# A change to a kernel

A Trainium2 kernel in raw Bass. Each change is traced through the code before it is run; then its result is given, and at the end why.

## The inputs

From the reference program:

~~~python
D_MODEL = 1024
BATCH = 1
SEQ = 512
DEPTH = 1
DEC_BATCH = 8
DEC_SEQ = 4
PAST_LEN = 256
PAGE_SIZE = 128
RET_HEADS = 4
RET_DK = 128
RET_DV = 128
RET_WIDTH = RET_HEADS * RET_DV
RET_CHUNK = 128
MOBA_HEADS = 8
MOBA_DH = 64
MOBA_WIDTH = MOBA_HEADS * MOBA_DH
MOBA_BLOCK = 256
MOBA_TOPK = 3
MOBA_QBLOCK = 128
N_GROUPS = 4
EXPERTS_PER_GROUP = 8
N_EXPERTS = N_GROUPS * EXPERTS_PER_GROUP
EXPERT_TOPK = 2
EXPERT_HIDDEN = 128
ALPHA = (2 * DEPTH) ** 0.25
BETA = (8 * DEPTH) ** -0.25
LN_EPS = 1e-5
W_IN = 4 * RET_WIDTH + 3 * MOBA_WIDTH + 2 * D_MODEL
kernel_name = "hybrid_retention_moba_hmoe_step"
F32 = jnp.float32
~~~

The reference program's inputs, by name, type and shape:

~~~text
x_prompt: float32 [1, 512, 1024]
x_sample: float32 [8, 4, 1024]
cache_k: float32 [1, 20, 128, 8, 64]
cache_v: float32 [1, 20, 128, 8, 64]
state_ret: float32 [1, 8, 4, 128, 128]
page_table: int32 [8, 2]
w_in: float32 [1, 1024, 5632]
b_merge: float32 [1, 2048]
gn_g: float32 [1, 512]
w_br_ret: float32 [1, 512, 1024]
w_br_moba: float32 [1, 512, 1024]
w_out: float32 [1, 1024, 1024]
ln1_g: float32 [1, 1024]
ln1_b: float32 [1, 1024]
w_router_group: float32 [1, 1024, 4]
b_router_group: float32 [1, 4]
w_router_expert: float32 [1, 4, 1024, 8]
b_router_expert: float32 [1, 4, 8]
w_exp_gate: float32 [1, 32, 1024, 128]
w_exp_up: float32 [1, 32, 1024, 128]
w_exp_down: float32 [1, 32, 128, 1024]
ln2_g: float32 [1, 1024]
ln2_b: float32 [1, 1024]
~~~

## The kernel

This version passes the check below. Parts that the changes do not touch are left out, as marked.

~~~python
from contextlib import ExitStack
import numpy as np
import concourse.bass as bass
from concourse import mybir
F32 = mybir.dt.float32
F32R = mybir.dt.float32r
I32 = mybir.dt.int32
U32 = mybir.dt.uint32
ALU = mybir.AluOpType
ACT = mybir.ActivationFunctionType
AX = mybir.AxisListType.X
P = 128
D = 1024
KD = D // P
NP, NS = 512, 32
T = NP + NS
HALF = T // 2
TT = NP // P + 1
SB, SL = 8, 4
PAST, PAGE = 256, 128
NPG = PAST // PAGE
RH, MH, DH = 4, 8, 64
G = 512
NE, NG, EPG = 32, 4, 8
CAP = 64
PAIRS = NE // 2
SLOTS = 11
OVT = (2 * T) // CAP + 1
OVP = (OVT + 1) // 2
COLS = PAIRS + OVP
EVEN = COLS + COLS % 2
EMPTY = 2048
ROWS = 2 * T + COLS
ALPHA = 2.0 ** 0.25
EPS = 1e-5
# ... lines 36 to 45 stand in the diff
CO = {}
_o = 0
for _n, _w in _CW:
    CO[_n] = (_o, _w)
    _o += _w
NCONST = _o
def constants():
    c = np.zeros((P, NCONST), np.float64)
    def put(name, rows, val):
        o, w = CO[name]
        c[:rows, o:o + w] = np.asarray(val, np.float64).reshape(rows, w)
    p = np.arange(P)
    put("ident", P, np.eye(P))
    put("before", P, (p[:, None] < p[None, :]))
    put("ones", P, np.ones((P, P)))
    put("iota", P, np.tile(p, (P, 1)))
    d = np.arange(512)[None, :] - 384 - p[:, None]
    put("dist", P, np.where(d <= 0, d, -BIG))
# ... lines 64 to 70 stand in the diff
    dt = (j[None, :] - j[:, None])
    put("sdecay", NS, np.stack([np.where(same & (dt >= 0), ks * np.exp(g * np.maximum(dt, 0)), 0) for g in lg], 1))
    put("qdec_s", P, np.tile(np.stack([np.exp(g * (j % SL + 1)) for g in lg], 0)[None], (P, 1, 1)))
    put("kdec_s", NS, np.stack([ks * np.exp(g * (SL - 1 - j % SL)) for g in lg], 1))
    put("bcol", P, np.tile((np.arange(SB)[:, None] == j[None, :] // SL)[None], (P, 1, 1)))
    put("brow", P, np.tile(j[:, None] // SL == np.arange(SB)[None, :], (RH, 1)))
    hp = np.arange(4)[None, :, None] * 2 + (p[:, None, None] // DH)
    put("headmask", P, (hp == np.arange(MH)[None, None, :]))
    s_of, h_of, q_of = p // NS, p % NS // SL, p % SL
    slope = np.array(SLOPES)[h_of]
    past = slope[:, None] * (np.arange(PAST)[None, :] - (PAST + q_of)[:, None])
    new = [np.where((j[None, :] // SL == 4 * g + s_of[:, None]) & (q_of[:, None] >= j[None, :] % SL),
                    slope[:, None] * (j[None, :] % SL - q_of[:, None]), -BIG) for g in range(2)]
    put("sbias", P, np.concatenate([new[0], past, new[1]], 1))
    put("own", P, h_of[:, None] == np.arange(MH)[None, :])
    put("fold", P, (s_of * SL + q_of)[:, None] == np.arange(4 * SL)[None, :])
    put("fold2", P, p[:, None] % CAP == np.arange(CAP)[None, :])
    put("i4", P, np.tile(np.arange(NG), (P, 1)))
    put("i8", P, np.tile(np.arange(EPG), (P, 1)))
    put("e64", P, np.tile(CAP * np.arange(NE), (P, 1)))
    tok = p[:, None] + P * np.arange(TT)[None, :]
    put("tokid", P, np.stack([np.where(tok < T, tok + c_ * T - EMPTY, 0) for c_ in range(2)], 1))
    put("valid", P, tok < T)
    put("iv", P, np.tile(np.arange(OVT), (P, 1)))
    put("eps", P, np.full((P, 1), EPS))
# ... lines 96 to 98 left out
        self.eng, self.sem, self.n = eng, sem, 0
# ... lines 100 to 107 left out
def hybrid_step(nc, xT_d, x_d, w_tiles, w_out_d, w_router, b_router, b_merge, gn_g, ln1_g, ln1_b, ln2_g, ln2_b,
# ... lines 109 to 111 left out
    with ExitStack() as ctx:
        def sb(name, shape, dt=F32):
            return ctx.enter_context(nc.sbuf_tensor(name, shape, dt))
        def sem(name):
            return ctx.enter_context(nc.semaphore(name))
        OM, TM = 0, 2560
        XT = TM + 5 * 2560
        FM = XT + KD * T
        RING = 5120
        EW = 3 * D
        ARENA = RING + 8 * EW
        WO = RING
        assert FM + 16 * T <= ARENA and WO + 10 * D <= XT
        def under(pad, tensors):
            with ExitStack() as here:
                if pad:
                    here.enter_context(nc.sbuf_tensor(f"pad_{tensors[0][0]}", [P, pad], F32))
                return [here.enter_context(nc.sbuf_tensor(n, shape, F32R)) for n, shape in tensors]
        w_hi1, w_lo1 = under(0, [("w_hi1", [P, D]), ("w_lo1", [P, D])])
        o_r, = under(FM, [("o_parts", [P, 16, T])])
        M_LO, R_LO, M_HI, R_HI = 0, 4, 8, 12
        m_lo, = under(XT, [("merged_lo", [P, KD, T])])
        wo_early, = under(WO, [("w_out_early", [P, 5, 2, D])])
        arena = sb("arena", [P, ARENA])
        def tile3(base, a, b, rows=P):
            return arena[0:rows, base:base + a * b].rearrange("p (a b) -> p a b", a=a)
# ... lines 138 to 140 left out
        fm = tile3(FM, 16, T)
        rk_t, rv_t, rg_t, mv_t = (tm[:, g] for g in (RK, RV, RG, MV))
        x_tm = tile3(0, TT, D)
        def expert(s):
            if s >= 8:
                return (cst[:, P:P + EW], scratch[:, 2048:2048 + EW],
                        w_ring[:, :, :].rearrange("p a n -> p (a n)")[:, 0:EW])[s - 8]
            at = RING + (s + 5) % 8 * EW
# ... lines 149 to 154 stand in the diff
        work = sb("work", [P, 2 * KD * T])
        def wo_part(k, lo):
            return wo_early[:, k, lo, :] if k < 5 else wo_late[:, k - 5, lo, :]
        def wo_raw(k):
            return arena[:, WO + (2 * k + 1) * D:WO + (2 * k + 2) * D] if k < 5 else work[:, (2 * k - 9) * D:(2 * k - 8) * D]
# ... lines 160 to 162 left out
        xgT = work[:, 2048:4096].rearrange("p (u k t) -> p u k t", u=2, k=KD)
        yo = work[:, 4352:6400].rearrange("p (u n) -> p u n", u=2)
        sg = work[:, 6400:6656].rearrange("p (u n) -> p u n", u=2)
        hid = work[:, 6656:6912].rearrange("p (u n) -> p u n", u=2)
        hidT = work[:, 6912:7168].rearrange("p (u n) -> p u n", u=2)
        picked = arena[:, RING:RING + 8 * D].rearrange("p (t g n) -> p t g n", t=4, g=2)
        dg = work[:, 8192:8704].rearrange("p (g t n) -> p g t n", g=2, t=4)
        w_ring = sb("w_ring", [P, 4, D])
        xg = [work[:, 0:1024], work[:, 1024:2048], w_ring[:, 3, :], work[:, 7168:8192]]
        cst = sb("cst", [P, NCONST])
        wr = sb("wr", [P, KD, NG + NE])
        br = sb("br", [P, NG + NE])
        bm = sb("bm", [P, 16])
        w_hi0, w_lo0 = under(3072, [("w_hi0", [P, D]), ("w_lo0", [P, D])])
        w_hi, w_lo = [w_hi0, w_hi1], [w_lo0, w_lo1]
        scratch = sb("scratch", [P, 5120])
        small = sb("small", [P, 2, 9])
        lg_m = scratch[:, 0:2560].rearrange("p (u n) -> p u n", u=2)
        sd = scratch[:, 2560:3584].rearrange("p (u n) -> p u n", u=2)
        past_st = cst[:, CO["room"][0]:CO["room"][0] + 6 * P].rearrange("p (u c v) -> p u c v", u=2, c=3)
        qbd = scratch[:, 3840:4864].rearrange("p (c q) -> p c q", c=4)
        qds = scratch[:, 4864:4992].rearrange("p (h q) -> p h q", h=RH)
        sds = scratch[:, 4992:5120].rearrange("p (h q) -> p h q", h=RH)
# ... lines 186 to 189 left out
        qm = w_ring[:, 3, 512:1024].rearrange("p (s h q) -> p s h q", s=4, h=RH)
# ... lines 191 to 194 left out
        lg_s = sb("lg_s", [P, NS + PAST])
# ... lines 196 to 198 left out
        gng = arena[:, 2048:2048 + G]
# ... lines 200 to 205 left out
        rtr = work[:, 4096:6400]
        logs = work[:, 6700:6700 + TT * 36].rearrange("p (t n) -> p t n", t=TT)
        nmax, ssum = small[:, 0, 0:8], small[:, 1, 0:8]
        nmax_s, ssum_s = small[:, 0, 8:9], small[:, 1, 8:9]
        gstat = sb("gstat", [P, RH * 4 + 1, 6])
        gmv = sb("gmv", [P, RH * 4 + 1, 2])
        gstd = sb("gstd", [P, RH * 4 + 1])
        lst = sb("lst", [P, 2, 2, 6])
        lmv = sb("lmv", [P, 2, 2])
        lsd = sb("lsd", [P, 2 * TT])
# ... lines 216 to 225 stand in the diff
        pt_i = sb("pt_i", [1, SB * NPG], I32)
        ps = ctx.enter_context(nc.psum_tensor("ps", [P, 8, 512], F32))
        def C(name, rows=P):
            o, w = CO[name]
            return cst[0:rows, o:o + w]
        ident = C("ident")
# ... lines 232 to 236 left out
        s_cst = sem("constants_loaded")
# ... lines 238 to 245 left out
        s_proj = sem("proj_done")
        s_pev = sem("proj_evacuated")
# ... lines 248 to 250 left out
        s_kst = sem("k_stored")
        s_out = sem("outputs_stored")
        s_hi = sem("weights_high_parts")
        s_xs = sem("x_piece_split")
# ... lines 255 to 261 stand in the diff
        s_ohm = sem("moba_high_parts")
        s_olo = sem("branch_low_parts")
        s_spl = sem("gate_and_branch_weights_split")
        s_tile = sem("gate_and_branch_tiles_done")
# ... lines 266 to 307 left out
        s_tri = sem("rank_matrices_ready")
# ... lines 309 to 312 left out
        s_idx = sem("slot_tokens_ready")
# ... lines 314 to 334 left out
        s_yg = [sem(f"rows_loaded{t}") for t in range(TT)]
# ... lines 336 to 407 left out
        def _(sp):
# ... lines 409 to 429 left out
            sp.dma_start(cst[:, P:NCONST], const_d[:, P:NCONST]).then_inc(s_cst, 16)
# ... lines 431 to 446 left out
            sp.dma_start(kp, tm[:, MK, 0:4, :]).then_inc(s_kst, 16)
            sp.dma_start(ks_, tm[0:NS, MK, 4, :]).then_inc(s_kst, 16)
            sp.wait_ge(s_trd, 2 + 20)
            sp.dma_start(vp, tm[:, MV, 0:4, :]).then_inc(s_out, 16)
            sp.dma_start(vs_, tm[0:NS, MV, 4, :]).then_inc(s_out, 16)
# ... lines 452 to 507 left out
            sp.dma_start(x_tm[:, 0:4, :], x_d[0:NP].rearrange("(t p) n -> p t n", p=P)).then_inc(s_x, 16)
            sp.dma_start(x_tm[0:NS, 4, :], x_d[NP:T]).then_inc(s_x, 16)
# ... lines 510 to 513 left out
            def load_parts(s, rows):
                sp.dma_start(expert(s)[:, 0:GU], rows[:, 0:GU]).then_inc(s_e[s], 16)
                sp.dma_start(expert(s)[:, GU:EW], rows[:, GU:EW]).then_inc(s_ed[s], 16)
# ... lines 517 to 520 left out
            for t in range(TT):
                sp.wait_ge(s_x1, t + 1)
                rows = P if t < 4 else NS
                sp.dma_start(x1_d[t * P:t * P + rows], x_tm[0:rows, t, :]).then_inc(s_x1s, 16)
# ... lines 525 to 549 left out
                        sp.dma_start(expert(s), experts_d[bass.ds(e, 1)].rearrange("o p n -> (o p) n")
                                     ).then_inc(s_ovw, 16)
            for u in range(2):
                sp.wait_ge(s_ys[u], 16 * PAIRS // 2)
# ... lines 554 to 566 stand in the diff
            sp.wait_ge(s_finl, 1)
            sp.dma_start(y_sample.rearrange("b l n -> (b l) n"), x_tm[0:NS, 4, :]).then_inc(s_out, 16)
            sp.wait_ge(s_sto, 32)
            sp.wait_ge(s_x1s, 16 * TT)
# ... lines 571 to 574 left out
        def _(pe):
            mm = nc.tensor.matmul
            def tr(out, in_, rows):
                return nc.tensor.transpose(out, in_, ident[0:rows, 0:rows])
# ... lines 579 to 583 left out
            def project_split(b, bank, half, x_hi, x_lo, first=False):
                for k in range(KD):
                    if first and k % (KD // XQ) == 0:
                        pe.wait_ge(s_xs, k // (KD // XQ) + 1)
                    m = split_products(ps[:, bank, 0:HALF], b, k, x_hi, x_lo, k,
                                       slice(half * HALF, (half + 1) * HALF), k == 0, k == KD - 1)
# ... lines 590 to 592 left out
            def group(i, token_major):
                for j in range(4):
                    n = 4 * i + j
                    pe.wait_ge(s_sp, n + 1)
                    pe.wait_ge(s_pev, n + 1)
                    project_split(j % 2, 2 * (j % 2), 0, xa_hi, xa_lo, first=j == 0 and token_major)
                    project_split(j % 2, 2 * (j % 2) + 1, 1, xa_hi, xa_lo).then_inc(s_proj, 1)
# ... lines 600 to 604 left out
            def turn(n, j):
                pe.wait_ge(s_pev, n + 3)
# ... lines 607 to 611 left out
                tr(ps[0:NS, b + 1, 0:P], stage[:, j % 2, NP:T], P).then_inc(s_tr, 1)
# ... lines 613 to 616 left out
            pe.wait_ge(s_pev, 30)
            pe.wait_ge(s_trd, 22)
            pe.wait_ge(s_fmc, 10)
            pe.wait_ge(s_cst, 16)
            def scores(jb):
# ... lines 622 to 625 left out
                if jb[0] == "inner":
                    for h in range(RH):
                        m = mm(ps[0:NS, b, h * NS:(h + 1) * NS], fm[:, 4 * FM_OF[RK] + h, NP:T],
                               fm[:, 4 * FM_OF[RQ] + h, NP:T], start=True, stop=True)
                elif jb[0] == "moba":
                    _, p, u, qb = jb
                    rows = slice(u * DH, (u + 1) * DH)
                    m = mm(ps[:, b, 0:P * (qb + 1)], fm[rows, 4 * FM_OF[MQ] + p, qb * P:(qb + 1) * P],
# ... lines 634 to 640 stand in the diff
                               start=True, stop=True)
                elif jb[0] == "samp":
                    g = jb[1]
                    new, past = new_past(g)
# ... lines 645 to 650 left out
                    for c in range(4):
                        m = mm(ps[:, b, new], qbd[:, c, 4 * g * NS:4 * (g + 1) * NS],
                               fm[:, 4 * FM_OF[MK] + c, NP:T], start=c == 0, stop=c == 3, skip_group_check=True)
                else:
                    _, g, h = jb
                    rows = slice(h * NS, (h + 1) * NS)
# ... lines 657 to 659 left out
                    m = mm(ps[:, b, :], kd4[rows, :], vm[rows, :, :].rearrange("p s v -> p (s v)"),
# ... lines 661 to 847 left out
            pe.wait_ge(s_tri, 1)
            before, ones = earlier[:, 0:P], earlier[:, P:2 * P]
# ... lines 850 to 896 left out
            pe.wait_ge(s_idx, 1)
# ... lines 898 to 928 left out
            for t in range(TT):
                if t == 4:
                    pe.wait_ge(s_cen, 1)
                pe.wait_ge(s_yg[t], 32)
                for half in range(2):
# ... lines 934 to 937 left out
                    for g in range(2):
                        m = mm(ps[g * CAP:(g + 1) * CAP, 2 * t + half, :], dg[:, g, t], picked[:, t, g, cols],
# ... lines 940 to 942 left out
        def _(act):
            A = nc.scalar.activation
# ... lines 945 to 953 left out
            act.sem_inc(s_pev, 2)
            def to_stage(i, copied):
                for j in range(4):
                    n = 4 * i + j
                    act.wait_ge(s_proj, n + 1)
# ... lines 959 to 961 left out
                    A(stage[:, j % 2].rearrange("p (h c) -> p h c", h=2), ps[:, 2 * (j % 2):2 * (j % 2) + 2, 0:HALF],
                      ACT.Identity).then_inc(s_pev, 1)
            with act.Fori(0, 2) as i:
                to_stage(i, True)
            act.wait_ge(s_fmc, 10)
            with act.Fori(2, 5) as i:
                to_stage(i, False)
# ... lines 969 to 980 stand in the diff
                if p == 0:
                    act.wait_ge(s_sp, 27)
                else:
                    act.wait_ge(s_su, used(("moba", p - 1, 1, 3)))
                for u in range(2):
                    m = A(bt[:, u], C("dist"), ACT.Identity, scale=SLOPES[2 * p + u])
                m.then_inc(s_bt, 1)
            def probs(jb):
                act.wait_ge(s_su, used(jb))
                if jb[0] == "moba":
                    _, p, u, qb = jb
                    l, at = logit(u, qb), 4 * u + qb
                    A(l, l, ACT.Exp, bias=nmax[:, at:at + 1], scale=-1.0, accum_out=ssum[:, at:at + 1]).then_inc(s_exp, 1)
                else:
                    A(lg_s[:], lg_s[:], ACT.Exp, bias=nmax_s, scale=-1.0, accum_out=ssum_s).then_inc(s_exp, 1)
            def copy_probs(jb):
                act.wait_ge(s_t, turns_done(jb))
                b = t_bank(T_IDX[jb])
                if jb[0] == "moba":
                    _, p, u, kb = jb
                    if p > 0:
                        act.wait_ge(s_o, done("pv", p - 1))
                    A(probs_t(u, kb), ps[:, b, 0:NP - kb * P], ACT.Identity).then_inc(s_tu, 1)
                else:
                    if jb[1] > 0:
                        act.wait_ge(s_o, done("sampv", 0))
                    A(pt_n[:, 0:2, :].rearrange("p k q -> p (k q)"), ps[:, b, 0:2 * P], ACT.Identity)
                    A(pt_n[0:NS, 2, :], ps[0:NS, b, 2 * P:3 * P], ACT.Identity).then_inc(s_tu, 1)
            biases(0)
            for kind, jb in ORDER:
# ... lines 1011 to 1016 left out
                elif kind == "O" and jb[0] == "pv":
                    act.wait_ge(s_o, O_IDX[jb] + 1)
                    A(o_r[:, M_HI + jb[1], 0:NP], ps[:, o_bank(jb), :], ACT.Identity).then_inc(s_ohm, 1)
                elif kind == "O" and jb == ("sel", 1):
                    act.wait_ge(s_ou, done("sel", 1))
                    act.wait_ge(s_qs, 1)
                    A(o_r[:, M_HI:M_HI + 4, NP:T], oTs, ACT.Identity).then_inc(s_otc, 1)
                elif (kind, jb) == ("N", ("std",)):
                    act.wait_ge(s_gst, 1)
                    A(gstd[:], gmv[:, :, 1], ACT.Sqrt, bias=C("eps")).then_inc(s_gsq, 1)
            def gate_values(m):
# ... lines 1028 to 1032 left out
                A(gate_s[:, n % 2, u].rearrange("p (h c) -> p h c", h=2), ps[:, 2 * u:2 * u + 2, 0:HALF], ACT.Sigmoid,
                  bias=bm[:, 8 * u + n:8 * u + n + 1]).then_inc(s_cgs, 1)
            for t in range(TT):
                act.wait_ge(s_ot, t + 1)
                b = t_bank(nT + t)
                cols = slice(t * P, (t + 1) * P) if t < 4 else slice(NP, T)
                r = P if t < 4 else NS
                A(o_r[:, R_HI:R_HI + 4, cols], ps[:, b, 0:4 * r].rearrange("p (c n) -> p c n", c=4), ACT.Identity
# ... lines 1041 to 1047 stand in the diff
            def merged_high(t, k0=0, k1=KD):
                r = P if t < 4 else NS
                if t >= 2:
                    act.wait_ge(s_y, t - 1)
                A(m_hi[:, t % 2, k0:k1, 0:r], merged[:, k0:k1, t * P:t * P + r], ACT.Identity).then_inc(s_mh, 1)
# ... lines 1053 to 1064 left out
            def std(n, r):
                act.wait_ge(s_var, n + 1)
                A(lsd[0:r, n:n + 1], lmv[0:r, n % 2, 1:2], ACT.Sqrt, bias=C("eps", r)).then_inc(s_std, 1)
            for t in range(TT):
# ... lines 1069 to 1071 left out
                std(t, r)
                act.wait_ge(s_x1t, t + 1)
                act.wait_ge(s_lg, t)
                for q in range(2):
# ... lines 1076 to 1081 stand in the diff
            A(dm, dm, ACT.Exp).then_inc(s_gexp, 1)
            def copy_tokens(n, u):
                act.wait_ge(s_xt, n + 1)
                if not isinstance(n, int):
                    act.wait_ge(s_gu, n)
                for q in range(2):
                    m = A(xgT[:, u, 4 * q:4 * q + 4, :], ps[:, q, :].rearrange("p (c n) -> p c n", c=4), ACT.Identity)
                m.then_inc(s_xc, 1)
            def silu(n, u):
                act.wait_ge(s_gu, n + 2)
                A(sg[:, u], ps[:, 2 + u, 0:P], ACT.Silu).then_inc(s_sl, 1)
            def copy_hidden(n, u):
                act.wait_ge(s_ht, n + 1)
                A(hidT[:, u], ps[:, 2 + u, 2 * P:3 * P], ACT.Identity).then_inc(s_hc, 1)
# ... lines 1096 to 1105 left out
            A(yo[:, 1, 512:1024], ps[:, 7, :], ACT.Identity).then_inc(s_yl, 1)
# ... lines 1107 to 1113 left out
            for t in range(TT):
                std(TT + t, P if t < 4 else NS)
                if t < 4:
                    act.wait_ge(s_cen, t + 1)
                    act.wait_ge(s_rs, t + 1)
                    A(x_tm[:, t, :], x_tm[:, t, :], ACT.Identity, scale=lsd[:, TT + t:TT + t + 1]).then_inc(s_nrm, 1)
        @block.gpsimd
        def _(pool):
            pv = nc.gpsimd
# ... lines 1123 to 1126 left out
            with pool.Fori(0, 2) as i:
                for j in range(4):
                    n = 4 * i + j
                    pool.wait_ge(s_pev, n + 3)
                    pv.tensor_copy(fm[:, bass.ds(n, 1), :].rearrange("p o n -> p (o n)"), stage[:, j % 2]
                                   ).then_inc(s_fmc, 1)
            pool.wait_ge(s_cst, 16)
            pool.wait_ge(s_trd, 2 + 8)
            for h in range(RH):
                k = rk_t[:, 0:4, h * P:(h + 1) * P]
                pv.tensor_tensor(k, k, C("kdec").rearrange("p (h t) -> p h t", h=RH)[:, h, :].unsqueeze(2)
                                 .to_broadcast([P, 4, P]), ALU.mult)
                m = pv.tensor_scalar(rk_t[0:NS, 4, h * P:(h + 1) * P], rk_t[0:NS, 4, h * P:(h + 1) * P],
                                     C("kdec_s", NS)[:, h:h + 1], None, ALU.mult)
# ... lines 1141 to 1143 left out
            pv.tensor_tensor(rg_t[:, 0:4, :], rg_t[:, 0:4, :], gng.unsqueeze(1).to_broadcast([P, 4, G]), ALU.mult)
            pv.tensor_tensor(rg_t[0:NS, 4, :], rg_t[0:NS, 4, :], gng[0:NS], ALU.mult).then_inc(s_rg, 1)
            pool.wait_ge(s_rg, 1)
            pool.wait_ge(s_pev, 30)
            ch.link(pv.tensor_tensor(qds, fm[:, 4 * FM_OF[RQ]:4 * FM_OF[RQ] + 4, NP:T],
                                     C("qdec_s").rearrange("p (h q) -> p h q", h=RH), ALU.mult))
            for c in range(4):
                m = pv.tensor_tensor(qbd[:, c].rearrange("p (s h q) -> p s h q", s=SB, h=MH),
                                     fm[:, 4 * FM_OF[MQ] + c, NP:T].rearrange("p (s q) -> p s q", s=SB)
                                     .unsqueeze(2).to_broadcast([P, SB, MH, SL]),
                                     C("headmask").rearrange("p (c h) -> p c h", c=4)[:, c].unsqueeze(1).unsqueeze(3)
                                     .to_broadcast([P, SB, MH, SL]), ALU.mult)
            m.then_inc(s_qs, 1)
            def mask_samples(g):
                bcol = C("bcol").rearrange("p (b q) -> p b q", b=SB)
                for s in range(4):
                    m = pv.tensor_tensor(qm[:, s], qds, bcol[:, 4 * g + s:4 * g + s + 1, :].to_broadcast([P, RH, NS]),
                                         ALU.mult)
                m.then_inc(s_qm, 1)
                pv.tensor_tensor(vm, rv4.unsqueeze(1).to_broadcast([P, 4, P]),
                                 C("brow")[:, 4 * g:4 * g + 4].unsqueeze(2).to_broadcast([P, 4, P]), ALU.mult
                                 ).then_inc(s_vm, 1)
# ... lines 1166 to 1176 stand in the diff
            pool.wait_ge(s_x1s, 16 * TT)
            pool.wait_ge(s_idx, 1)
            def gather(dst, at, done):
                pv.indirect_dma_start(dst, None, x1_d, bass.IndirectOffsetOnAxis(at.bitcast(U32), 0),
                                      bounds_check=T - 1, oob_is_err=False).then_inc(done, 16)
            def scatter(at, src, done):
                pv.indirect_dma_start(rows_d, bass.IndirectOffsetOnAxis(at.bitcast(U32), 0), src, None,
# ... lines 1184 to 1189 left out
            for n in range(PAIRS + 1):
                if n >= 4:
                    pool.wait_ge(s_xt, n - 3)
                gather(xg[n % 4], idx_i[:, n:n + 1], s_gx[n % 4])
# ... lines 1194 to 1201 left out
            with pool.If(nov > 0):
                with pool.Fori(0, nov) as i:
# ... lines 1204 to 1207 left out
                    pv.tensor_tensor(idle[:], C("eps"), C("eps"), ALU.add).then_inc(s_idle, 1)
# ... lines 1209 to 1211 left out
                    pv.tensor_tensor(idle[:], C("eps"), C("eps"), ALU.add).then_inc(s_idle, 1)
# ... lines 1213 to 1215 left out
                    pv.tensor_tensor(idle[:], C("eps"), C("eps"), ALU.add).then_inc(s_ovd, 1)
            for t in range(TT - 1):
                pool.wait_ge(s_nrm, t + 1)
                pv.tensor_tensor(x_tm[:, t, :], x_tm[:, t, :], ln_b, ALU.add).then_inc(s_fin, 1)
        @block.vector
        def _(dve):
# ... lines 1222 to 1228 left out
            def split_weights(b, j, loaded, split_before, done):
# ... lines 1230 to 1232 left out
                v.tensor_tensor(w_lo[b][:], w_ring[:, j, :], w_hi[b][:].bitcast(F32), ALU.subtract).then_inc(done, 1)
            split_weights(0, 0, 16, 0, s_sp)
            for q in range(XQ):
# ... lines 1236 to 1238 left out
                v.tensor_tensor(xa_lo[:, k, :], xT[:, k, :], xa_hi[:, k, :].bitcast(F32), ALU.subtract
                                ).then_inc(s_xs, 1)
            split_weights(1, 1, 16, 1, s_sp)
            with dve.Fori(0, 5) as i:
                for j in range(4):
                    n = 4 * i + j
                    dve.wait_ge(s_proj, n + 1)
                    split_weights(j % 2, (j + 2) % 4, 16 * (i + (j + 2) // 4 + 1), n + 2, s_sp)
                    dve.wait_ge(s_tr, n + 3)
                    b = 4 + 2 * (j % 2)
                    gi = tm[:, bass.ds(i, 1)].rearrange("p o t n -> p (o t) n")
                    v.tensor_copy(gi[:, 0:4, j * P:(j + 1) * P], ps[:, b, :].rearrange("p (t n) -> p t n", t=4))
                    v.tensor_copy(gi[0:NS, 4, j * P:(j + 1) * P], ps[0:NS, b + 1, 0:P]).then_inc(s_trd, 1)
# ... lines 1252 to 1258 stand in the diff
                bank = s_bank(jb)
                dve.wait_ge(s_s, used(jb))
                if jb[0] == "inner":
                    m = v.tensor_tensor(sds[0:NS], ps[0:NS, bank, 0:RH * NS].rearrange("p (h q) -> p h q", h=RH),
                                        C("sdecay", NS).rearrange("p (h q) -> p h q", h=RH), ALU.mult)
                elif jb[0] == "moba":
                    _, p, u, qb = jb
                    w, at = P * (qb + 1), 4 * u + qb
# ... lines 1267 to 1269 left out
                    m = v.tensor_tensor_reduce(logit(u, qb), ps[:, bank, 0:w], bt[:, u, 512 - w:512], -1.0, BIG,
                                               ALU.add, ALU.min, nmax[:, at:at + 1])
                elif jb[0] == "samp":
# ... lines 1273 to 1275 left out
                    m = v.tensor_tensor_reduce(lg_s[:], ps[:, bank, 0:NS + PAST], C("sbias")[:, NS * g:NS * g + NS + PAST],
                                               -1.0, BIG, ALU.add, ALU.min, nmax_s)
                elif jb[0] == "ret":
# ... lines 1279 to 1281 left out
                    m = v.tensor_tensor(sd[:, h % 2].rearrange("p (c n) -> p c n", c=4),
                                        ps[:, bank, :].rearrange("p (c n) -> p c n", c=4),
                                        C("cmask").rearrange("p (h n) -> p h n", h=RH)[:, h:h + 1, :]
                                        .to_broadcast([P, 4, P]), ALU.mult)
# ... lines 1286 to 1368 left out
            def split_tile(m):
# ... lines 1370 to 1372 left out
                elif m == 1:
                    dve.wait_ge(s_o, done("pv", 3))
# ... lines 1375 to 1389 left out
            for t in range(TT):
# ... lines 1391 to 1393 left out
                if t == 2:
                    dve.wait_ge(s_otc, 1)
                    v.tensor_tensor(o_r[:, M_LO:M_LO + 4, NP:T], oTs, o_r[:, M_HI:M_HI + 4, NP:T].bitcast(F32),
                                    ALU.subtract).then_inc(s_olo, 1)
                    split_tile(2)
                dve.wait_ge(s_otc, t + 2)
                v.tensor_tensor(o_r[:, R_LO:R_LO + 4, cols], ps[:, b, 0:4 * r].rearrange("p (c n) -> p c n", c=4),
                                o_r[:, R_HI:R_HI + 4, cols].bitcast(F32), ALU.subtract).then_inc(s_olo, 1)
            def merge(n):
# ... lines 1403 to 1409 left out
                v.tensor_tensor(tb, g[:, 1], ps[:, 6:8, 0:HALF], ALU.mult).then_inc(s_cbu, 1)
                dve.wait_ge(s_cbu, n + 2)
                v.tensor_tensor(mg, mg, tb, ALU.add).then_inc(s_mg, 1)
            def wo_low(k):
                dve.wait_ge(s_woh, k + 1)
                v.tensor_tensor(wo_part(k, 1), wo_raw(k), wo_part(k, 0).bitcast(F32), ALU.subtract).then_inc(s_wol, 1)
            def merged_low(t, n, k0=0, k1=KD):
# ... lines 1417 to 1419 left out
                v.tensor_tensor(low, merged[:, k0:k1, cols],
                                m_hi[:, t % 2, k0:k1, 0:P if t < 4 else NS].bitcast(F32), ALU.subtract).then_inc(s_ml, 1)
# ... lines 1422 to 1479 left out
            tt_, ts_, tr_ = v.tensor_tensor, v.tensor_scalar, v.tensor_reduce
# ... lines 1481 to 1517 left out
            tt_(dgl, gl, bc(gmax, NG), ALU.subtract).then_inc(s_gexp_i, 1)
# ... lines 1519 to 1525 left out
            tt_(dm, m2, m1, ALU.subtract).then_inc(s_gexp_i, 1)
# ... lines 1527 to 1531 left out
            tt_(sel, s1.rearrange(flat), s2.rearrange(flat), ALU.add).then_inc(s_msk, 1)
# ... lines 1533 to 1538 left out
            tt_(wts[:, 1, :], wts[:, 0, :], dm, ALU.mult).then_inc(s_wt, 1)
# ... lines 1540 to 1546 left out
            L(tt_(over, tot.unsqueeze(2).to_broadcast([P, NE, more]),
                  C("e64")[:, 1:more + 1].unsqueeze(1).to_broadcast([P, NE, more]), ALU.is_gt))
            L(tr_(nov_, over, AX, ALU.add))
            tt_(pos, rank, C("e64").unsqueeze(1).to_broadcast(b32), ALU.add)
            L(v.tensor_tensor_scan(incl, one, nov_, 0.0, ALU.mult, ALU.add))
            L(v.scalar_tensor_tensor(off, incl, float(NE - 1), nov_, ALU.add, ALU.subtract))
            L(v.scalar_tensor_tensor(off, off, float(CAP), C("e64"), ALU.mult, ALU.subtract))
            L(v.scalar_tensor_tensor(ge, rank, float(CAP), off.unsqueeze(1).to_broadcast(b32), ALU.is_ge, ALU.mult))
            L(tt_(pos, pos, ge, ALU.add))
            both = tmp(160, 2, TT * NE)
            at = tmp(1600, 2, TT * NE)
            slf = tmp(1300, 2 * TT)
            L(tt_(at, pos.rearrange("p t e -> p (t e)").unsqueeze(1).to_broadcast([P, 2, TT * NE]), both, ALU.mult))
            L(tr_(slf, at.rearrange("p c (t e) -> p (c t) e", t=TT), AX, ALU.add))
            L(v.tensor_copy(slot_i[:].rearrange("p c t -> p (c t)"), slf))
            lo_i, hi_i = lohi[:, 0], lohi[:, 1]
            ts_(lo_i, slot_i[:], P - 1, None, ALU.bitwise_and)
            L(ts_(hi_i, slot_i[:], 7, None, ALU.logical_shift_right))
            lof, hif = tmp(2230, 2, TT), tmp(2240, 2, TT)
            eq_hi = work[:, 2048:2048 + 2 * TT * EVEN].rearrange("p (n q) -> p n q", n=2 * TT)
            v.tensor_copy(lof, lo_i)
            L(v.tensor_copy(hif, hi_i))
            for c in range(2):
                o = slice(c * TT, (c + 1) * TT)
                v.tensor_tensor(oh_lo[:, o], C("iota").unsqueeze(1).to_broadcast([P, TT, P]),
                                lof[:, c].unsqueeze(2).to_broadcast([P, TT, P]), ALU.is_equal)
                L(v.tensor_tensor(eq_hi[:, o], C("iota")[:, 0:EVEN].unsqueeze(1).to_broadcast([P, TT, EVEN]),
                                  hif[:, c].unsqueeze(2).to_broadcast([P, TT, EVEN]), ALU.is_equal))
                v.tensor_tensor(oh_hi[:, o], eq_hi[:, o],
                                C("tokid")[:, c * TT:(c + 1) * TT].unsqueeze(2).to_broadcast([P, TT, EVEN]),
                                ALU.mult).then_inc(s_oh, 1)
# ... lines 1578 to 1587 stand in the diff
            L(tt_(ev[0:1], i1.unsqueeze(1).to_broadcast([1, OVT, NE]),
                  C("iv", 1).unsqueeze(2).to_broadcast([1, OVT, NE]), ALU.is_le))
            L(tr_(evs[0:1, 0:OVT], ev[0:1], AX, ALU.add))
            L(v.memset(ev_i[:], 0))
            L(ts_(ev_i[0:1, 0:OVT], evs[0:1, 0:OVT], float(NE - 1), None, ALU.min))
            L(ts_(evs[0:1, 32:32 + OVP], C("iota", 1)[:, 0:OVP], 2.0, incl[0:1, NE - 1:NE], ALU.mult, ALU.is_lt))
# ... lines 1594 to 1598 left out
            ts_(scaled_id, ident, ALPHA, None, ALU.mult)
            for c, scale in enumerate((ALPHA, wcol[NS:2 * NS, 2 * TT:2 * TT + 1], wcol[2 * NS:3 * NS, TT - 1:TT])):
                r = slice(c * NS, (c + 1) * NS)
                ts_(stack_s[r], ident[r, r], scale, None, ALU.mult)
            tt_(dg, C("fold2").unsqueeze(1).unsqueeze(2).to_broadcast([P, 2, 4, CAP]),
                wcol[:, 0:2 * TT].rearrange("p (g t) -> p g t", g=2)[:, :, 0:4].unsqueeze(3).to_broadcast([P, 2, 4, CAP]),
# ... lines 1605 to 1630 left out
            with dve.If(nov > 0):
                with dve.Fori(0, nov) as i:
                    dve.wait_ge(s_ovd, i + 1)
                    v.tensor_copy(row_o[:], row_i[:, bass.ds(PAIRS + i, 1)])
                    v.tensor_copy(idx_o[:], idx_i[:, bass.ds(PAIRS + i, 1)]).then_inc(s_ovi, 1)
# ... lines 1636 to 1648 left out
            def centre(t):
# ... lines 1650 to 1652 left out
                for q in range(2):
                    cols = slice(q * 512, (q + 1) * 512)
                    m = v.scalar_tensor_tensor(x_tm[0:r, t, cols], ps[0:r, b + q, :], lmv[0:r, n % 2, 0:1],
                                               ln_g[0:r, cols], ALU.subtract, ALU.mult)
# ... lines 1657 to 1665 left out
            z = x_tm[0:NS, TT - 1, :]
            v.scalar_tensor_tensor(z, z, lsd[0:NS, 2 * TT - 1:2 * TT], ln_b[0:NS], ALU.mult, ALU.add
                                   ).then_inc(s_finl, 1)
def kernel(x_prompt, x_sample, cache_k, cache_v, state_ret, page_table, w_in, b_merge, gn_g, w_br_ret, w_br_moba,
# ... lines 1670 to 1674 left out
        return np.ascontiguousarray(a)
    def tiles(w):
        k, n = w.shape
        return w.reshape(k // P, P, n // P, P).transpose(2, 1, 0, 3).reshape(n // P, P, k)
# ... lines 1679 to 1685 stand in the diff
    both = np.stack([second, branch], 1).reshape(2 * KD, P, D)
    gate_up = np.concatenate([np.asarray(w_exp_gate)[0], np.asarray(w_exp_up)[0]], 2).reshape(NE, KD, P, 2 * P)
    ck = np.asarray(cache_k)[0]
    n_pool = ck.shape[0]
    wrt = np.concatenate([np.asarray(w_router_group)[0],
                          np.asarray(w_router_expert)[0].transpose(1, 0, 2).reshape(D, NE)], 1)
    arrays = {
        "xT": c(x.T.reshape(KD, P, T).transpose(1, 0, 2)),
        "x": c(x),
        "w_tiles": c(np.concatenate([first, both], 0)),
# ... lines 1696 to 1702 left out
        "experts": c(np.concatenate([gate_up.transpose(0, 2, 1, 3).reshape(NE, P, 2 * D), np.asarray(w_exp_down)[0]], 2)),
        "kT_pool": c(ck.reshape(n_pool, PAGE, 4, P).transpose(0, 2, 3, 1)),
        "v_pool": c(np.asarray(cache_v)[0].reshape(n_pool, PAGE, G)),
# ... lines 1706 to 1709 left out
    outs = [(1, NP, D), (SB, SL, D), (1, 1, NP, MH, DH), (1, 1, NP, MH, DH), (1, 1, RH, P, P),
            (1, SB, SL, MH, DH), (1, SB, SL, MH, DH), (1, SB, RH, P, P)]
# ... lines 1712 to 1715 left out
    args.append(nc.dram_tensor("x1_rows", (T, D), F32, kind="Internal").ap())
# ... lines 1717 to 1720 left out
~~~

## The check

Each version is built for the chip and then run in the instruction-level simulator with its race detector on. The run must end, and the outputs must be finite and agree with the reference within bounds. A version can fail by a data race, a semaphore race, a deadlock, NaN or inf, wrong values, a read of memory that it has not written, or a refusal by the build. The simulator fills memory that was never written with NaN and refuses most reads of bytes that still belong to an earlier tile. The race detector takes semaphore waits and drains, with what follows from them, as order. Queue order serves between TensorE's matmuls and transposes, except in the row-tile case below; on another engine it does not order a compute instruction's write after an earlier compute instruction's read, whatever the distance. It also counts as data races, when nothing orders them, two engines on one PSUM bank and 32-partition quadrant, reads included; two matmuls from different row tiles of one tiling mode into one bank and quadrant; and two Pool instructions in which different Q7 cores both read or both write the same 16 partitions, the cores being counted from each operand's start partition. A wait on an engine's compute instruction covers its earlier compute instructions. Most reads of SBUF or PSUM bytes last written under another tensor's name are refused, padding included.

## Change 1, to the kernel above

~~~diff
--- before.py
+++ after.py
@@ -36,10 +36,10 @@
 BIG = 1e30
 SLOPES = [2.0 ** (-8.0 * (h + 1) / MH) for h in range(MH)]
 GAMMAS = [1.0 - 2.0 ** (-5.0 - h) for h in range(RH)]
-MK, RK, RV, RG, MV, MQ, RQ = range(7)
+MK, RK, RV, RG, MV, RQ, MQ = range(7)
 FM_OF = {MK: 0, RK: 1, MQ: 2, RQ: 3}
 _CW = [("ident", P), ("dist", 512),
-       ("cmask", RH * P), ("qdec", RH * P), ("room", 6 * P), ("kdec", RH * 4), ("sdecay", RH * NS), ("qdec_s", RH * NS), ("kdec_s", RH),
+       ("cmask", RH * P), ("qdec", RH * HALF), ("room", 6 * P), ("kdec", RH * 4), ("sdecay", RH * NS), ("qdec_s", RH * NS), ("kdec_s", RH),
        ("bcol", SB * NS), ("brow", SB), ("headmask", 4 * MH), ("sbias", NS + PAST + NS), ("own", MH),
        ("fold", 4 * SL),
        ("before", P), ("ones", P), ("iota", P), ("fold2", CAP), ("i4", NG), ("i8", EPG), ("e64", NE), ("tokid", 2 * TT), ("valid", TT), ("iv", OVT), ("eps", 1)]
@@ -64,7 +64,7 @@
     lg = np.log(np.array(GAMMAS))
     ks = float(P) ** -0.5
     put("cmask", P, np.stack([np.where(p[None, :] >= p[:, None], ks * np.exp(-g * (p[:, None] + 1)), 0) for g in lg], 1))
-    put("qdec", P, np.tile(np.stack([np.exp(g * (p + 1)) for g in lg], 0)[None], (P, 1, 1)))
+    put("qdec", P, np.tile(np.stack([np.exp(g * (np.arange(HALF) % P + 1)) for g in lg], 0)[None], (P, 1, 1)))
     put("kdec", P, np.tile(np.stack([ks * np.exp(g * (P - 1 - p)) for g in lg], 1)[:, :, None], (1, 1, 4)))
     j = np.arange(NS)
     same = (j[:, None] // SL == j[None, :] // SL)
@@ -149,6 +149,7 @@
             return arena[:, at:at + EW]
         xa_hi, xa_lo = under(0, [("xa_hi", [P, KD, T]), ("xa_lo", [P, KD, T])])
         oh_lo, oh_hi = under(0, [("slot_in_pair", [P, 2 * TT, P]), ("pair_of_slot", [P, 2 * TT, EVEN])])
+        earlier, = under(6912, [("earlier", [P, 2 * P])])
         sel_t, = under(4096, [("selected", [P, TT, NE])])
         sel = sel_t[:]
         wo_late, m_hi = under(0, [("w_out_late", [P, 3, 2, D]), ("merged_hi", [P, 2, KD, P])])
@@ -216,10 +217,9 @@
         wts = sb("wts", [P, 2, TT])
         slot_i = sb("slot_i", [P, 2, TT], I32)
         row_f = sb("row_f", [P, COLS])
-        past_f = sb("past_f", [P, COLS])
+        past_f = work[:, 6656:6656 + COLS]
         row_i = sb("row_i", [P, COLS], I32)
         row_o = sb("row_o", [P, 1], I32)
-        earlier = sb("earlier", [P, 2 * P], F32R)
         idx_i = sb("idx_i", [P, COLS], I32)
         idx_o = sb("idx_o", [P, 1], I32)
         ev_i = sb("ev_i", [1, 2 * OVP + 2], I32)
@@ -255,7 +255,6 @@
         s_sp = sem("weights_split")
         s_kdec = sem("retention_keys_scaled")
         s_qs = sem("sample_queries_spread")
-        s_qd = sem("retention_queries_decayed")
         s_qm = sem("sample_queries_masked")
         s_vm = sem("sample_values_masked")
         s_bt = sem("distance_biases_ready")
@@ -554,13 +553,12 @@
             sp.wait_ge(s_ovd, nov + 1)
             for t in range(TT):
                 r = P if t < 4 else NS
-                for c in range(2):
-                    rows = rows_d[c * T + t * P:c * T + t * P + r]
-                    if t < 4:
-                        sp.dma_start(picked[c * CAP:(c + 1) * CAP, t], rows.rearrange("(g p) n -> p g n", g=2)
-                                     ).then_inc(s_yg[t], 16)
-                    else:
-                        sp.dma_start(x_tm[(c + 1) * NS:(c + 2) * NS, t, :], rows).then_inc(s_yg[t], 16)
+                both = rows_d[0:2 * T].rearrange("(c x) n -> c x n", c=2)[:, t * P:t * P + r]
+                if t < 4:
+                    for g in range(2):
+                        sp.dma_start(picked[:, t, g], both[:, g * CAP:(g + 1) * CAP]).then_inc(s_yg[t], 16)
+                else:
+                    sp.dma_start(x_tm[NS:3 * NS, t, :], both).then_inc(s_yg[t], 32)
             for t in range(4):
                 sp.wait_ge(s_fin, t + 1)
                 sp.dma_start(y_prompt[0, t * P:(t + 1) * P, :], x_tm[:, t, :]).then_inc(s_out, 16)
@@ -634,7 +632,6 @@
                            fm[rows, 4 * FM_OF[MK] + p, 0:P * (qb + 1)], start=True, stop=True)
                 elif jb[0] == "ret":
                     h = jb[1]
-                    pe.wait_ge(s_qd, 1)
                     for c in range(4):
                         cols = slice(c * P, (c + 1) * P)
                         m = mm(ps[:, b, cols], fm[:, 4 * FM_OF[RK] + h, cols], fm[:, 4 * FM_OF[RQ] + h, cols],
@@ -969,12 +966,10 @@
             act.wait_ge(s_trd, 2 + 16)
             A(rg_t[:, 0:4, :], rg_t[:, 0:4, :], ACT.Silu)
             A(rg_t[0:NS, 4, :], rg_t[0:NS, 4, :], ACT.Silu).then_inc(s_sig, 1)
-            for g in (MQ, RQ):
-                for j in range(4):
-                    act.wait_ge(s_proj, 4 * g + j + 1)
-                    A(fm[:, 4 * FM_OF[g] + j, :].rearrange("p (h c) -> p h c", h=2),
-                      ps[:, 2 * (j % 2):2 * (j % 2) + 2, 0:HALF], ACT.Identity,
-                      scale=DH ** -0.5 if g == MQ else 1.0).then_inc(s_pev, 1)
+            for j in range(4):
+                act.wait_ge(s_proj, 4 * MQ + j + 1)
+                A(fm[:, 4 * FM_OF[MQ] + j, :].rearrange("p (h c) -> p h c", h=2),
+                  ps[:, 2 * (j % 2):2 * (j % 2) + 2, 0:HALF], ACT.Identity, scale=DH ** -0.5).then_inc(s_pev, 1)
             act.wait_ge(s_par, 64)
             act.wait_ge(s_cst, 16)
             def biases(p):
@@ -1041,7 +1036,6 @@
                   ).then_inc(s_otc, 1)
                 if t == 0:
                     gate_values(0)
-            A(earlier[:], cst[:, CO["before"][0]:CO["before"][0] + 2 * P], ACT.Identity).then_inc(s_tri, 1)
             def wo_high(k):
                 act.wait_ge(s_wo[k], 16)
                 A(wo_part(k, 0), wo_raw(k), ACT.Identity).then_inc(s_woh, 1)
@@ -1076,6 +1070,7 @@
                     m = A(x1T[:, 4 * q:4 * q + 4, 0:r],
                           ps[:, 4 + q, :].rearrange("p (c n) -> p c n", c=4)[:, :, 0:r], ACT.Identity)
                 m.then_inc(s_x1c, 1)
+            A(earlier[:], cst[:, CO["before"][0]:CO["before"][0] + 2 * P], ACT.Identity).then_inc(s_tri, 1)
             act.wait_ge(s_gexp_i, 1)
             A(dgl, dgl, ACT.Exp).then_inc(s_gexp, 1)
             act.wait_ge(s_gexp_i, 2)
@@ -1166,11 +1161,6 @@
             pool.wait_ge(s_sp, 28)
             pool.wait_ge(s_mv, 16 * 12)
             mask_samples(0)
-            for h in range(RH):
-                q = fm[:, 4 * FM_OF[RQ] + h, 0:NP].rearrange("p (c n) -> p c n", c=4)
-                m = pv.tensor_tensor(q, q, C("qdec").rearrange("p (h n) -> p h n", h=RH)[:, h:h + 1, :]
-                                     .to_broadcast([P, 4, P]), ALU.mult)
-            m.then_inc(s_qd, 1)
             pool.wait_ge(s_o, done("cross", 0))
             pool.wait_ge(s_s, used(("skv", 0, 3)))
             mask_samples(1)
@@ -1252,7 +1242,15 @@
             for n in range(20, 26):
                 dve.wait_ge(s_proj, n + 1)
                 split_weights(n % 2, (n + 2) % 4, 16 * ((n + 2) // 4 + 1), n + 2, s_sp)
-            dve.wait_ge(s_cst, 16)
+                if n < 24:
+                    if n == 20:
+                        dve.wait_ge(s_cst, 16)
+                    h, b = n - 20, 2 * (n % 2)
+                    q, decay = fm[:, 4 * FM_OF[RQ] + h, :], C("qdec")[:, h * HALF:(h + 1) * HALF]
+                    skip = HALF % P
+                    v.tensor_tensor(q[:, 0:HALF], ps[:, b, 0:HALF], decay, ALU.mult)
+                    v.tensor_tensor(q[:, HALF:NP], ps[:, b + 1, 0:NP - HALF], decay[:, skip:skip + NP - HALF], ALU.mult)
+                    v.tensor_copy(q[:, NP:T], ps[:, b + 1, NP - HALF:HALF]).then_inc(s_pev, 1)
             dve.wait_ge(s_kst, 32)
             dve.wait_ge(s_rg, 1)
             def scores(jb):
@@ -1578,10 +1576,10 @@
             dve.wait_ge(s_ohu, 1)
             held = ps[:, 6, 256:256 + COLS]
             ts_(row_f[:], held, float(EMPTY), None, ALU.add)
-            L(ts_(past_f[:], held, float(T - EMPTY), float(T), ALU.is_ge, ALU.mult))
-            L(tt_(past_f[:], row_f[:], past_f[:], ALU.subtract))
+            L(ts_(past_f, held, float(T - EMPTY), float(T), ALU.is_ge, ALU.mult))
+            L(tt_(past_f, row_f[:], past_f, ALU.subtract))
             L(ts_(past_f[0:1], past_f[0:1], float(T - 1), None, ALU.min))
-            v.tensor_copy(idx_i[:], past_f[:]).then_inc(s_idx, 1)
+            v.tensor_copy(idx_i[:], past_f).then_inc(s_idx, 1)
             L(v.scalar_tensor_tensor(row_f[0:1], C("iota", 1)[:, 0:COLS], float(2 * T), row_f[0:1], ALU.add, ALU.min))
             v.tensor_copy(row_i[:], row_f[:]).then_inc(s_row, 1)
             i1 = incl[0:1]
@@ -1679,7 +1677,7 @@
     x = np.concatenate([np.asarray(x_prompt).reshape(NP, D), np.asarray(x_sample).reshape(NS, D)], 0)
     w = np.asarray(w_in)[0]
     at = dict(zip((RQ, RK, RV, RG, MQ, MK, MV), range(0, 7 * G, G)))
-    order = [w[:, at[g]:at[g] + G] for g in (MK, RK, RV, RG, MV, MQ, RQ)] + [w[:, 7 * G:7 * G + D]]
+    order = [w[:, at[g]:at[g] + G] for g in (MK, RK, RV, RG, MV, RQ, MQ)] + [w[:, 7 * G:7 * G + D]]
     first = tiles(np.concatenate(order, 1))
     second = tiles(w[:, 7 * G + D:])
     branch = np.concatenate([tiles(np.asarray(w_br_ret)[0]), tiles(np.asarray(w_br_moba)[0])], 2)
~~~

### Trace

1. The hunks, in order.
- Group numbers: RQ becomes 5, MQ becomes 6. `qdec` in `_CW` grows from 4·128 to 4·272 columns.
- `constants()`: `qdec` values are taken over `np.arange(HALF) % P`.
- `earlier` moves under `work`, at 6912..7168. `past_f` becomes `work[:, 6656:6681]`.
- `s_qd` is removed.
- SP's row loads change: for t<4, two DMAs each fill all of `picked[:, t, g]`; for t=4, one DMA has increment 32.
- PE loses `wait_ge(s_qd, 1)`.
- ACT evacuates only MQ (tiles 24..27), and the copy into `earlier` moves after the x1T copies.
- Pool loses the decay multiplication and its increment.
- DVE gains the evacuation of RQ (tiles 20..23) with decay, incrementing `s_pev`, and its `s_cst` wait moves into n=20.
- `past_f` call forms change. The weight order in `kernel` is swapped to match.

2. Group order. Host order is (MK, RK, RV, RG, MV, RQ, MQ), the same as the range. `FM_OF` keeps RQ at fm 12..15 and MQ at 8..11. DVE writes `4 * FM_OF[RQ] + h` with h = 0..3, and ACT writes MQ with scale `DH ** -0.5`. The destinations agree with the readers.

3. Decay values. HALF = 272 and skip = 272 % 128 = 16. The first half uses columns 0..271, whose value is (j % 128)+1. The second half covers tokens 272..511, which is 240 columns, with decay indices 16..255: token 272 has residue 16 and token 511 has residue 127, index 255 % 128 = 127. The sample tokens come from `ps[:, b + 1, 240:272]`, 32 columns, undecayed, as `qds` needs. VectorE takes one PSUM input and one SBUF input, which is legal. The values are right.

4. Constants under expert(8). `cst[:, P:P+3072]` is overwritten late. Early entries now sum to 512+512+1088+768+16+128+128+4+256+8+32+320+8+32 = 3812, at least 3072, so `before` and later entries stay clear. `past_st` follows `CO["room"]`, so it does not touch `qdec`. Closed.

5. Space. COLS = 16+9 = 25. The change adds 576 floats and frees 256+25, a net of +295 floats or 1180 bytes per partition. The large printed tensors are 29696+8704+4096+4466+340+5120 = 52422 floats of about 53,200, and the small printed ones come to about 630. Some 190 floats remain, but allocations on omitted lines prevent a full total. It stays an open risk.

6. `s_pev` had one engine raising it; now ACT and DVE both do. Starting value is 2, and ACT adds 20 for tiles 0..19, giving 22. DVE adds 4 for tiles 20..23 and ACT adds 4 for 24..27, giving 30. The final waits for 30 need every increment, so they are unambiguous. The intermediate waits above 22 are PE's `pe.wait_ge(s_pev, n + 1)`, meant to say that tile n−2 has left its banks.

7. First hand-over, ACT to DVE. Can DVE's increment for tile 20 come before ACT's for tile 19? DVE's last trip has n=19 and executes `dve.wait_ge(s_tr, n + 3)`, 22. The transpose of tile 19 follows `pe.wait_ge(s_pev, n + 3)`, 22, which at that point only ACT's increments can supply. So DVE's tile 20 follows ACT's tile 19. This side closes.

8. Second hand-over, DVE to ACT. Can ACT's increment for tile 24 come before DVE's for tile 23? PE starts tile 24 on `s_sp >= 25` and `s_pev >= 25`. The value 25 is 22 plus tiles 20, 21 and 22. The split of tile 24 is in DVE's trip n=22, before the evacuation of tile 22. Nothing here requires evacuation 23. Tile 24 ends with `then_inc(s_proj, 1)`, value 25. ACT waits only `act.wait_ge(s_proj, 4 * MQ + j + 1)`, 25, and raises `s_pev`. Its earlier waits (`s_trd` 18, for instance) concern older tiles. So increments 23 (DVE) and 24 (ACT) are unordered.

9. Who consumes that? PE before tile 25 waits `s_sp >= 26` and `s_pev >= 26`. `split_weights` for tile 25 stands in DVE's trip n=23, ahead of the three evacuation instructions, so `s_sp` 26 does not cover them. The value 26 is reached by {20, 21, 22, 23} or by {20, 21, 22, 24}. In the second case PE writes banks 2 and 3 for tile 25 while DVE may still read banks 2 and 3 for tile 23. The wait for tile 26 at 27 is similar: without 23 it could take 24 and 25.

10. Would the simulated timing bring this about? Tile 24 needs 16 rounds of split products on PE while DVE has one split and three short operations, so DVE will normally be first. In that run the bytes are right and the data accesses look ordered. Yet the wait at 26 can be met by either increment with no ordering between them, which is a semaphore race by the stated rule. Lines 600 to 604, 607 to 611 and 613 to 616 of PE are left out. An extra wait between groups 5 and 6 could order it only if it covered DVE's tile 23. `s_pev` is the semaphore DVE raises with evacuation 23 itself, and ACT's printed path to its first MQ tile has no wait that covers it.

11. Removed `s_qd`. Its readers were PE's `ret` scores. DVE's decayed writes are now covered by `pe.wait_ge(s_pev, 30)`, and Pool's `qds` read by `pool.wait_ge(s_pev, 30)`. DVE reads `qdec` after `s_cst` 16 at n=20. Closed.

12. `earlier` at 6912..7168 overlaps `merged_hi` (6144..8192). ACT's copy comes after its last `s_x1c` copy, whose transposes follow the last merge product. `logs` occupies 6700..6880 and `past_f` 6656..6681, both disjoint from it. `hidT` covers the same columns, but ACT writes it under `work` before use, and the rank matmuls precede the slot indices and gathers. PE waits `s_tri` 1 before reading. Closed on the printed lines.

13. Row loads. `both[:, g*64:(g+1)*64]` is [2, 64, 1024] and `picked[:, t, g]` is [128, 1024], with equal counts and row c·64+p in both, as before. Whether the builder takes unequal ranks is not shown. `s_yg[t]` reaches 32 either way. For increment 32 the Trainium skill's DMA page says the sequencer adds the excess over 16, so only the full 32 means landed, and PE waits for 32.

14. Weighing. The arithmetic, aliases and removed waits close. Smaller doubts are space and the DMA shapes, both resting on unseen matter. The fault followed through is the wait `s_pev >= 26`, which unordered DVE and ACT increments can meet. The bank overlap is only a consequence on an unusual schedule, so the expected report is a semaphore race.

Verdict before the run: it fails with a semaphore race (chance of passing: 13 in 100).

### Result

The version failed with a semaphore race.

~~~text
SemaphoreRace: Activation (I-4262) increments semaphore 121:proj_evacuated from 26 to 27 and is not ordered after PE (I-1218)'s wait for it >= 26, which can be met by DVE (I-5161) (incremented it to 26) and also by this update: on hardware the wait may pass after either.
~~~

## Trying a fix

Steps 8 and 9: Activation's 26 to 27 is the MQ evacuation of tile 24, DVE's increment to 26 is tile 23, and PE's wait >= 26 precedes tile 25. ACT must itself wait for DVE's four RQ increments, 22 + 4 = 26, before its first MQ evacuation.

~~~diff
--- before.py
+++ after.py
@@ -967,4 +967,5 @@
             A(rg_t[:, 0:4, :], rg_t[:, 0:4, :], ACT.Silu)
             A(rg_t[0:NS, 4, :], rg_t[0:NS, 4, :], ACT.Silu).then_inc(s_sig, 1)
+            act.wait_ge(s_pev, 26)
             for j in range(4):
                 act.wait_ge(s_proj, 4 * MQ + j + 1)
~~~

Before ACT's MQ loop only its own 22 and DVE's four increments exist, so 26 is unambiguous and later ACT increments follow it. DVE's tile 23 needs `s_proj` 24, not ACT's tile 24, so no printed cycle arises. The patch adds no space. The remaining risk is a hidden fault in the moved `earlier`, the reshaped row loads with increment 32, or left-out lines. Chance of passing: 85 in 100.

The patched version passed the check.

The run confirms that `act.wait_ge(s_pev, 26)` orders the hand-over, and that the moved `earlier`, the row loads and the space pass together; the patched version was not run on a chip. It cures the fault and keeps the whole change. It gives up ACT's freedom to evacuate tile 24 before DVE finishes tile 23. No other printed place needs mending.

## Why change 1 failed

An increment that a wait did not count, but that can also meet it in place of one it counted, is a semaphore race when it is ordered neither after the wait nor after the increments that the wait counted. ACT's increment for tile 24 is ordered after neither PE's wait for 26 nor DVE's increment for tile 23. Before the change, ACT evacuated RQ and MQ in its own queue order, so each count named its tiles.

A chip could be harmed. If DVE's split for tile 25, which precedes evacuation 23, is held by its weight load, ACT can count tile 24 first. PE then writes banks 2 and 3 while DVE reads them, a collision by the Trainium skill's PSUM page (not run).

The trace in hindsight. Steps 8 and 9 decided it. The last sentence of step 9 is false: before tile 26 PE also waits for `s_sp` at 27, which DVE raises in trip n=24, after evacuation 23, so the wait at 27 cannot be met without tile 23. Step 4 is false: it enters "32" for `fold`, which is 4·4 = 16, so the sum is 3796, not "3812"; the conclusion stands. Step 5 is false: "4466" should be 4450, "52422" should be 52406, and "Some 190 floats remain" should be about 170. The patched version's pass settles the open doubts on space and on the DMA shapes of step 13. Steps 7 and 10 leaned on left-out PE lines; step 10's guess that DVE is first agrees with the message, where DVE made 26.

To carry over. When part of the evacuation under one counting semaphore moves to another engine, check at each hand-over, in both directions, that each increment of the engine taking over is ordered after the other engine's increments that a wait is meant to count, or after that wait itself; otherwise, unless another wait of the consumer already covers those increments or its wait needs every increment, a consumer's count no longer names its tiles. Making the first increment wait for the other engine's last, as the patch does, is one way.
